# A change to a kernel

A Trainium2 kernel in Tile. Each change is traced through the code before it is run; then its result is given, and at the end why.

## The inputs

From the reference program:

~~~python
D_MODEL = 1024
BATCH = 1
SEQ = 512
DEPTH = 1
CHUNK = 64
N_META = 16
N_HEADS = 8
HEAD_DIM = 64
V_HEAD_DIM = 2 * HEAD_DIM
ATT_QK = N_HEADS * 2 * HEAD_DIM
ATT_V = N_HEADS * V_HEAD_DIM
CONV_CH = D_MODEL
CONV_K = 31
D_FF = 2816
FFN_CONV_K = 3
QB = 128
NEG_INF = -1e30
IN_COLS = 2 * ATT_QK + ATT_V + 2 * CONV_CH + 2 * D_MODEL
MIX_W = D_MODEL
MLSTM_HEADS = 4
MLSTM_DH = 3 * D_MODEL // 32
MLSTM_W = MLSTM_HEADS * MLSTM_DH
LRU_BLOCKS = 6
LRU_BW = D_MODEL // 16
LRU_W = LRU_BLOCKS * LRU_BW
LRU_CONV = 4
RG_C = 8.0
ATT_HEADS = 4
ATT_DH = D_MODEL // 16
ATT_W = ATT_HEADS * ATT_DH
IDX_HEADS = 4
IDX_DIM = 64
TOPK_MAX = 256
Q_BLOCK = CHUNK
D_FF_2 = 11 * D_MODEL // 4
FFN_CONV = 3
EPS = 1e-6
IN_SPLITS = (MLSTM_W, MLSTM_W, MLSTM_W, MLSTM_W, MLSTM_HEADS, MLSTM_HEADS,
             LRU_W, LRU_W,
             ATT_W, ATT_W, ATT_W, IDX_HEADS * IDX_DIM, IDX_DIM, IDX_HEADS)
D_IN = sum(IN_SPLITS)
_drawn_inputs = setup_inputs
def setup_inputs(seed=0):
    out = dict(first_inputs(seed))
    for name, value in second_inputs(seed + 1).items():
        if name != "x":
            out[name + "_2"] = value
    return out
def setup_inputs(seed=0):
    import zlib
    import numpy as np
    out = dict(_drawn_inputs(seed))
    spreads = {}
    factors = {'conv_ln_b': 3.434,
     'b_igate_2': 64.0,
     'b_fgate_2': 22.488,
     'lru_b_a_2': 59.626,
     'lru_b_x_2': 23.119,
     'ffn_conv_b_2': 6.942}
    for name, (base, spread) in spreads.items():
        noise = np.random.default_rng([zlib.crc32(name.encode()), seed]).standard_normal(out[name].shape)
        drawn = base * np.exp(spread * noise) if base else spread * noise
        out[name] = __import__('jax').numpy.asarray(drawn.astype(out[name].dtype))
    for name, factor in factors.items():
        out[name] = (out[name] * factor).astype(out[name].dtype)
    return out
~~~

## The kernel

This version passes the check below. Parts that the changes do not touch are left out, as marked.

~~~python
from contextlib import ExitStack
import concourse.bass as bass
import concourse.tile as tile
from concourse import mybir
from concourse.masks import make_identity
from concourse._compat import with_exitstack
F32 = mybir.dt.float32
F32R = mybir.dt.float32r
BF = mybir.dt.bfloat16
I32 = mybir.dt.int32
AF = mybir.ActivationFunctionType
ALU = mybir.AluOpType
AX = mybir.AxisListType
ADD, SUB, MUL, MAX, MIN = ALU.add, ALU.subtract, ALU.mult, ALU.max, ALU.min
P = 128
D = 1024
KD = D // P
SEQ = 512
NMETA = 16
NT = SEQ + NMETA
Q0 = NMETA - 2
NQ = NT - Q0
FF = 2816
KF = FF // P
CK = 31
# ... lines 26 to 39 left out
TABLES = {AF.Exp: 0, AF.Tanh: 0, AF.Silu: 1, AF.Gelu_apprx_tanh: 2, AF.Sqrt: 3}
# ... lines 41 to 91 left out
class Lane:
    def __init__(self, b, eng, act):
        self.b, self.eng, self.act, self.t, self.table = b, eng, act, 0.0, None
    def cost(self, name, outs, ins, func):
# ... lines 96 to 98 left out
        if self.act:
            c = (0.05 if ps else 0.093) + n * 0.833e-3 + 0.093 * (cols + len(outs) - 1)
            tb = TABLES.get(func)
# ... lines 102 to 125 left out
class Build:
# ... lines 127 to 135 left out
        self.wp = pool("wp", 3)
# ... lines 137 to 142 left out
        self.V, self.S = Lane(self, tc.nc.vector, False), Lane(self, tc.nc.scalar, True)
        self.units1 = units1()
        self.tasks, self.bg, self.feed = [], [], None
# ... lines 146 to 151 left out
    def due(self, *aps):
        return max(self.model.ready(self.model.blocks(a)) for a in aps) - self.pe - self.SLACK
# ... lines 154 to 182 left out
    def nm(self, s):
        self.n += 1
        return f"{s}_{self.n}"
    def slot(self, dt=F32):
        return self.act.tile([P, 2, NT], dt, name=self.nm("act"), tag="act")
    def flat(self, n, dt=F32):
        return self.slot(dt).rearrange("p a n -> p (a n)")[:, :n]
    def psum(self, width, bufs, at_width=1024):
# ... lines 191 to 193 left out
        pool = self.tc.tile_pool(name=f"ps{width}", bufs=2, space=bass.MemoryType.PSUM, reuse_waits="tile")
# ... lines 195 to 197 left out
        return self.reuse("mm", 2, self.ps.tile([P, self.width], F32, name=self.nm("mm"), tag="mm"))
# ... lines 199 to 213 left out
        t = self.ps.tile([P, self.at_width], F32, name=self.nm("at"), tag=f"at{i}", bufs=1)
# ... lines 215 to 228 left out
    def sm(self, cols, tag, dt=F32, bufs=None):
        return self.small.tile([P, cols], dt, name=self.nm(tag), tag=tag, bufs=bufs)
# ... lines 231 to 235 left out
    def mm(self, out, lhsT, rhs, start=True, stop=True):
        n = free(rhs)
        if rhs.dtype == F32:
            c = max(0.213, n * 4 / 2400)
        elif rhs.dtype == F32R:
            c = max(0.107, n / 2400 + 0.003)
        else:
            c = max(0.03, n / 2400)
        self.pe_op(c, out, [lhsT, rhs])
        self.nc.tensor.matmul(out, lhsT, rhs, start=start, stop=stop)
# ... lines 246 to 265 left out
    def load_params(self):
# ... lines 267 to 275 left out
        for name, r in self.PARAMS:
            ap = io[name]
            flat = ap.rearrange("a b -> (a b)") if len(ap.shape) == 2 else (
# ... lines 279 to 289 left out
        i, pt = yield from self.at_get()
# ... lines 291 to 294 left out
    def col(self, name, j, n=1):
        o = self.off[name] + j
        return self.par[:, o : o + n]
# ... lines 298 to 301 left out
        V = self.V
# ... lines 303 to 310 left out
        V = self.V
# ... lines 312 to 316 left out
        V.tensor_tensor(a, y, y, op=MUL)
        V.scalar_tensor_tensor(a, a, -0.5, v, op0=MUL, op1=MUL)
        V.scalar_tensor_tensor(y, a, 1.5, y, op0=ADD, op1=MUL)
# ... lines 320 to 324 left out
        V = self.V
        d, z, z2, s = self.sm(n, "l1d"), self.sm(n, "l1z"), self.sm(n, "l1q"), self.sm(n, "l1s")
        V.tensor_scalar(d, y, 2.0, None, op0=ADD)
        V.reciprocal(d, d)
        V.tensor_tensor(z, y, d, op=MUL)
        V.tensor_tensor(z2, z, z, op=MUL)
# ... lines 331 to 334 left out
        V.tensor_tensor(s, s, z2, op=MUL)
        V.scalar_tensor_tensor(out, s, 2.0, z, op0=ADD, op1=MUL)
# ... lines 337 to 342 left out
        i, pt = yield from self.at_get(first)
# ... lines 344 to 349 left out
        i, pt = yield from self.at_get(first)
# ... lines 351 to 373 left out
        self.S.activation(h, src, AF.Copy, scale=wcol)
# ... lines 375 to 378 left out
        for kind, j in self.units1:
# ... lines 380 to 382 left out
        for nme in ("w_conv_out", "w_out"):
# ... lines 384 to 418 left out
        raw = self.reuse("raw", 3, self.wp.tile([P, 1024], F32, name=self.nm("raw"), tag="raw"))
# ... lines 420 to 487 left out
    def load_x(self):
        nc, io, V, S = self.nc, self.io, self.V, self.S
# ... lines 490 to 493 left out
        xt = [self.flat(D) for _ in range(5)]
        xs = [self.flat(D) for _ in range(5)]
        v = self.sm(5, "xv")
        V.memset(v, 1.0)
        at = (1, 2, 3, 4, 0)
        w8 = self.flat(P)
# ... lines 500 to 520 left out
        def scale(ts, r, g):
            c = slice(512 * g, 512 * g + 512)
# ... lines 523 to 531 left out
        def square(t):
            S.activation(xs[t][: rows[t]], xt[t][: rows[t]], AF.Square, accum_out=v[: rows[t], at[t] : at[t] + 1])
        def prepare():
            S.activation(self.sm(1, "yw"), v[:, 0:1], AF.Sqrt)
# ... lines 536 to 539 left out
            for t in range(4):
# ... lines 541 to 544 left out
                if t == 0:
                    r = yield from inverse(0, 2)
                    for g in range(2):
                        scale((4, 0), r, g)
            r = yield from inverse(2, 3)
            scale((1, 2, 3), r, 0)
# ... lines 551 to 554 left out
            for j in range(2):
                S.activation(self.res[j][:, 0:512], rawv(j), AF.Copy)
            yield self.due(xs[3][:, 0:512])
            yield 4.0
            scale((1, 2, 3), r, 1)
            for j in range(2, 4):
                S.activation(self.res[j][:, 0:512], rawv(j), AF.Copy)
        def parts(p):
            for j in range(p, KD, 2):
# ... lines 564 to 567 left out
                n = self.slot(F32R)
# ... lines 569 to 574 left out
        def raw():
# ... lines 576 to 579 left out
            for j in range(4):
                S.activation(self.res[j][:, 512:], pr[:, j * NMETA : (j + 1) * NMETA], AF.Copy)
            self.at_put(i)
            for j in range(4, KD):
# ... lines 584 to 587 left out
                S.activation(self.res[j], pr[:, :NT], AF.Copy)
# ... lines 589 to 594 left out
        pt = self.mm_ps()
# ... lines 596 to 598 left out
    def lam_col(self):
        nc, io, V = self.nc, self.io, self.V
        t = self.flat(256)[0:1].rearrange("p (a n) -> p a n", n=64)
        for i, nme in enumerate(("lambda_q1", "lambda_k1", "lambda_q2", "lambda_k2")):
            nc.sync.dma_start(t[:, i, :], io[nme])
        pr = self.flat(128)[0:1].rearrange("p (a n) -> p a n", n=64)
        s = self.const.tile([1, 2], F32, name="lams")
        d = self.const.tile([1, 1], F32, name="lamd")
        self.nlam = self.const.tile([P, 1], F32, name="nlam")
        def go():
            V.tensor_tensor(pr[:, 0], t[:, 0], t[:, 1], op=MUL)
            V.tensor_tensor(pr[:, 1], t[:, 2], t[:, 3], op=MUL)
            V.tensor_reduce(s, pr, axis=AX.X, op=ADD)
            yield self.due(s)
            self.S.activation(s, s, AF.Exp)
            yield self.due(s)
            V.tensor_tensor(d, s[:, 1:2], s[:, 0:1], op=SUB)
            V.tensor_scalar(d, d, -(0.8 - 0.6), None, op0=ADD)
            yield self.due(d)
            i, pt = yield from self.at_get()
            self.mm(pt[:, 0:1], self.ones[0:1, :], d)
# ... lines 620 to 636 stand in the diff
            ops.append(lambda: V.tensor_tensor(csum, csum, a, op=ADD))
        return ops
    def attention(self, tp, h, qk, vs, ctx):
# ... lines 640 to 655 stand in the diff
                for m in range(2):
                    mm(pt[:, 512 * m : 512 * m + L], q(m), k(m, 0, L))
                if i == 0:
                    for m in range(2):
                        mm(pt[0:2, 512 * m + 256 : 512 * m + 272], qT[64 * m : 64 * m + 64, 0:2], k(m, 0, 16))
                yield self.due(pt)
                V.memset(pair(pt)[0:64, :, L - 64 : L], NEG)
                if i == 0:
# ... lines 664 to 671 stand in the diff
                self.at_put(i_at)
            else:
                for m in range(2):
                    i_at, pt = yield from self.at_get()
                    mm(pt[:, 248:512], q(m), k(m, 0, 264), True, True)
# ... lines 677 to 684 stand in the diff
            return e, l
        def first():
            for i in range(4):
                while i >= used[0] + 2:
                    yield 0.2
                made.append((yield from softmax(i)))
# ... lines 691 to 697 stand in the diff
            yield self.due(pt)
            S.activation(vt[:, :512], pt[:, :512], AF.Copy)
# ... lines 700 to 712 stand in the diff
                yield self.due(a)
                i_at, pt = yield from self.at_get()
                for t in range(i + 1):
# ... lines 716 to 722 stand in the diff
            def values(i, i_at, pt, aT):
                o = pt[:, 640:768]
# ... lines 725 to 731 stand in the diff
                S.activation(o_sb[:, 1, i * P : (i + 1) * P], ob, AF.Square, accum_out=ss0[:, i : i + 1])
                self.at_put(i_at)
            V.tensor_copy(v16[:, h, :], vt[0:16, 0:P])
            V.tensor_copy(th16[:, h, :], sg[:, 0:2])
            for i in range(4):
                while len(made) <= i:
                    yield 0.1
                e, l = made[i]
                yield self.due(e, l)
                weigh(i, e, l)
                tpos = yield from turn(i, e[:, 0, :])
# ... lines 743 to 757 stand in the diff
                tr(pt[:, i * P : (i + 1) * P], o_sb[:, 1, i * P : (i + 1) * P])
            yield self.due(pt)
            S.activation(o_sb[:, 0, :512], pt[:, :512], AF.Copy, scale=w8)
            self.at_put(i_at)
            yield self.due(o_sb)
            V.scalar_tensor_tensor(ya[:, 2:NQ], sg[:, 2:NQ], 1.0, o_sb[:, 0, :512], op0=ADD, op1=MUL)
        return first(), second()
    def first_queries(self, ctx, xa, yav):
        nc, V, S, mm, tr = self.nc, self.V, self.S, self.mm, self.tr
        sx, v16, th16, w8, _ = ctx
        c = self.const
        mx = c.tile([2, 16], F32, name="xmx")
        s3 = sx.rearrange("p h m k -> p (h m) k")
# ... lines 771 to 777 stand in the diff
        V.tensor_reduce(xl2, s3, axis=AX.X, op=ADD)
        V.reciprocal(xl, xl)
        V.tensor_scalar(xl[:, :, 1], xl[:, :, 1], self.nlam[0:2], None, op0=MUL)
        V.tensor_tensor(s3, s3, xl2[:, :, None].to_broadcast([2, 16, 16]), op=MUL)
        V.tensor_tensor(xa, sx[:, :, 0, :], sx[:, :, 1, :], op=ADD)
        yield self.due(xa)
        i_at, pt = yield from self.at_get()
# ... lines 785 to 792 left out
        for h in range(8):
            mm(po[0:2, h * P : (h + 1) * P], xaT[:, 2 * h : 2 * h + 2], v16[:, h, :])
        yield self.due(po)
        xo, xq = self.flat(D)[0:2], self.flat(D)[0:2]
        S.activation(xo, po[0:2, :], AF.Copy)
# ... lines 798 to 800 left out
        xv = self.sm(8, "xov")
        hv = lambda a: a.rearrange("p (h e) -> p h e", e=P)
        V.tensor_reduce(xv[0:2], hv(xq), axis=AX.X, op=ADD)
        V.tensor_scalar(xv[0:2], xv[0:2], 1.0 / P, 1e-6, op0=MUL, op1=ADD)
        r = self.rsqrt(xv[0:2], 8, p=2)
        V.tensor_tensor(hv(xq), hv(xo), r[0:2, :, None].to_broadcast([2, 8, P]), op=MUL)
        yield self.due(xq)
        i_at, pt = yield from self.at_get()
# ... lines 809 to 811 left out
        xy, xg = self.sm(16, "xy"), self.sm(16, "xg")
        S.activation(xy, pt[:, 0:16], AF.Copy, scale=w8)
# ... lines 814 to 832 left out
    def layer_norm(self, cvv, csum, us):
        V, S, mm = self.V, self.S, self.mm
        V.tensor_scalar(csum, csum, 1.0 / D, None, op0=MUL)
        yield self.due(csum)
        i_at, pt = yield from self.at_get(True)
        for a, b in ((0, 512), (512, NQ)):
            mm(pt[:, a:b], self.ones, csum[:, a:b])
        yield self.due(pt)
        acc = self.slot()
        mu = acc[:, 1, :NQ]
        S.activation(mu, pt[:, :NQ], AF.Copy)
        self.at_put(i_at)
        yield self.due(mu)
        sq = self.slot()
        add, flush = self.sq_sums(acc[:, 0, :NQ], [sq[:, 0, :NQ], sq[:, 1, :NQ]])
        for j in range(9):
            if j < 8:
                V.tensor_tensor(cvv(j), cvv(j), mu, op=SUB)
            if j:
                yield self.due(cvv(j - 1))
                add(cvv(j - 1))
# ... lines 854 to 858 left out
        rB = acc[:, 1, :NQ]
        yield from self.bcast_cols(r, W5, rB, True)
        yield self.due(rB)
        half = self.sm(16, "lnh")
        V.tensor_scalar(half[:, 0:8], self.col("conv_ln_w", 0, 8), 0.5, None, op0=MUL)
        V.tensor_scalar(half[:, 8:16], self.col("conv_ln_b", 0, 8), 0.5, None, op0=MUL)
        def finish(p):
            th = (sq[:, 0, :NQ], sq[:, 1, :NQ], acc[:, 0, :NQ])[p]
            for j in range(p, 8, 3):
                x, t = cvv(j), self.slot(F32R)
# ... lines 869 to 875 left out
                S.activation(t[:, 0, :NQ], x, AF.Copy)
                yield self.due(t)
                V.tensor_tensor(t[:, 1, :NQ], x, t[:, 0, :NQ].bitcast(F32), op=SUB)
# ... lines 879 to 881 left out
    def block1_mix(self, raw):
        nc, tc, io, V, S = self.nc, self.tc, self.io, self.V, self.S
        with ExitStack() as es:
            tp = es.enter_context(tc.tile_pool(name="b1", bufs=2, reuse_waits="tile"))
            cv, ya = [None] * 4, [None] * 4
            cvv = lambda j: cv[j // 2][:, j % 2, :NQ]
            yav = lambda j: ya[j // 2][:, j % 2, :NQ]
            w8 = self.const.tile([P, 1], F32, name="w8")
            cs_v = self.slot()
            csum = cs_v[:, 0, :NQ]
            sx = cs_v[0:2, 1, 0:256].rearrange("p (h m k) -> p h m k", h=8, m=2)
            xa = cs_v[0:2, 1, 256:384].rearrange("p (h k) -> p h k", h=8)
# ... lines 894 to 899 stand in the diff
                V.tensor_scalar(halfw, halfw, 0.5, None, op0=MUL)
                V.tensor_scalar(w8, self.col("subln_w", 0), 0.5 * (1.0 - (0.8 - 0.6)), None, op0=MUL)
                state["params"] = True
                yield 8.0
                yield from self.turn_params(4, self.nset)
            def runner(part):
                for h in range(8):
                    while len(atts) <= h:
                        yield 0.3
                    yield from atts[h][part]
                if part:
                    state["att"] = True
            self.start(raw(), 4.0)
            self.start(params(), 14.0)
            self.start(self.lam_col()(), 12.0)
            self.start(runner(0))
            self.start(runner(1))
            hold = {}
            def glu(s):
                def e_b(p):
                    hold["tb"] = self.slot()
                    S.activation(hold["tb"][:, 0, :NT], p, AF.Tanh, scale=0.5)
                def e_a(p):
                    while len(self.bg) > CK + 2:
                        self.bg.pop(0)()
                    u = tp.tile([P, CK - 1 + NT], F32, name=self.nm("u"), tag="u")
                    nc.gpsimd.memset(u[:, : CK - 1], 0.0)
                    V.scalar_tensor_tensor(u[:, CK - 1 :], hold["tb"][:, 0, :NT], 1.0, p, op0=ADD, op1=MUL)
# ... lines 928 to 934 stand in the diff
                        for u in range(2):
                            kk = k - 2 * u
                            if 0 <= kk < 8:
                                if kk == 0:
                                    ws.append(self.w_take())
                                self.until(lambda: self.xn[kk] is not None)
# ... lines 941 to 946 left out
                    self.one(SEG_ALL, self.xn, e_b)
                    self.one(SEG_ALL, self.xn, e_a)
                if s == 7:
                    self.start(after_conv())
            def head(h, i):
                def e_q(p):
# ... lines 953 to 959 stand in the diff
                    hold["vs"] = self.slot()
                    S.activation(hold["vs"][:, 0, :], p, AF.Copy)
                def e_g(p):
                    S.activation(hold["vs"][:, 1, :NQ], p, AF.Tanh, scale=0.5)
                    atts.append(self.attention(tp, h, hold["qk"], hold["vs"], (sx, v16, th16, w8, yav(h), state)))
                self.one(SEG_ALL if i in (1, 2) else SEG_Q, self.xn, (e_q, e_k, e_v, e_g)[i])
            us = [None] * 8
            def after_conv():
                while self.bg:
                    yield 0.3
                yield from self.layer_norm(cvv, csum, us)
            def first():
                while "heads" not in state:
                    yield 0.3
                yield from self.first_queries((sx, v16, th16, w8, None), xa, yav)
                state["xq"] = True
            self.start(first())
            tg = [None] * 4
            tgv = lambda j: tg[j // 2][:, j % 2, :NQ]
            def gate(j):
                if j % 2 == 0:
                    tg[j // 2] = self.slot()
                self.one(SEG_Q, self.xn, lambda p: S.activation(tgv(j), p, AF.Tanh, scale=0.5))
            for kind, j in self.units1:
                if kind == "u":
                    glu(j)
                elif kind == "g":
# ... lines 987 to 990 left out
            def e_c(p, j):
                V.scalar_tensor_tensor(tgv(j), tgv(j), 1.0, p, op0=ADD, op1=MUL)
                def rest():
                    while "xq" not in state or (j == 7 and "att" not in state):
                        yield 0.3
                    V.scalar_tensor_tensor(yav(j), tgv(j), 0.5, yav(j), op0=MUL, op1=ADD)
                    t = self.slot(F32R)
                    yield self.due(yav(j))
                    self.S.activation(t[:, 0, :NQ], yav(j), AF.Copy)
                    yield self.due(t)
                    V.tensor_tensor(t[:, 1, :NQ], yav(j), t[:, 0, :NQ].bitcast(F32), op=SUB)
# ... lines 1002 to 1004 left out
            acc, sq = self.slot(), self.slot()
            add, flush = self.sq_sums(acc[:, 0, :NQ], [sq[:, 0, :NQ], sq[:, 1, :NQ]])
            self.hn = []
            def e_o(p, j):
                x = self.res[j][:, Q0:NT]
                V.tensor_tensor(x, x, p, op=ADD)
                t = self.slot(F32R)
                self.hn.append(t)
                self.split_scaled(t, x, self.col("norm_ffn_w", j), NQ)
                add(x)
            self.pairs(SEG_H, ms, e_o, have=lambda k: len(ms) > k)
            def stats():
# ... lines 1017 to 1021 left out
                rB = self.rb_tile()[:, :NQ]
# ... lines 1023 to 1036 left out
    def ffn_act(self, tg, tv, g, func):
# ... lines 1038 to 1040 left out
        self.V.tensor_tensor(tg, tg, tv, op=MUL)
        yield self.due(tg)
        self.S.activation(g[:, 0, :SEQ], tg, AF.Copy)
        yield self.due(g)
        self.V.tensor_tensor(g[:, 1, :SEQ], tg, g[:, 0, :SEQ].bitcast(F32), op=SUB)
    def block1_ffn(self):
        nc, tc, io, V, S = self.nc, self.tc, self.io, self.V, self.S
        with tc.tile_pool(name="f1", bufs=2, reuse_waits="tile") as tp:
            gs, ready = [], []
            def conv(x, t, f):
                w = lambda k: self.col("ffn_dw_w", k * 44 + f)
                yield self.due(x)
                S.activation(t, x[:, 2:NQ], AF.Identity, scale=w(2), bias=self.col("ffn_dw_b", f))
# ... lines 1054 to 1056 left out
            for p in range(KF):
                out = []
                def evac(pt, i, p=p, out=out):
                    self.until(lambda: self.rB is not None)
                    x = tp.tile([P, NQ], F32, name=self.nm("fx"), tag=f"fx{i}")
                    V.tensor_tensor(x, pt[:, 256 : 256 + NQ], self.rB, op=MUL)
                    t = tp.tile([P, SEQ], F32, name=self.nm("ft"), tag=f"ft{i}")
# ... lines 1064 to 1066 left out
                    else:
                        g = self.slot(F32R)
# ... lines 1069 to 1084 left out
            V.tensor_tensor(wfp, self.col("norm_final_w", 0, 8), self.col("norm_mix_pre_2", 0, 8), op=MUL)
            wf2 = self.const.tile([P, 8], F32, name="wf2")
            V.tensor_tensor(wf2, self.col("norm_final_w", 0, 8), self.col("norm_final_w", 0, 8), op=MUL)
            self.until(lambda: len(ready) == KF or len(self.tasks) <= 1)
            ss, sqt = self.slot(), self.slot()
# ... lines 1090 to 1092 left out
            def sums():
                if late:
                    j, sq = late.pop()
# ... lines 1096 to 1122 left out
        self.RB = None
        def stats():
# ... lines 1125 to 1135 left out
            RB = self.rb_tile()[:, :SEQ]
# ... lines 1137 to 1174 left out
        V = self.V
# ... lines 1176 to 1182 left out
        V.tensor_tensor(out, out, y, op=ADD)
    def consts2(self, c):
        nc = self.nc
        io, V = self.io, nc.vector
# ... lines 1187 to 1189 left out
        V.tensor_scalar(self.tri, self.maskS, 0.0, None, op0=ALU.is_ge)
# ... lines 1191 to 1194 left out
        for i, nme in enumerate(("b_igate_2", "b_fgate_2")):
# ... lines 1196 to 1210 left out
        for n, nme in enumerate(("lru_w_a_2", "lru_w_x_2")):
# ... lines 1212 to 1222 left out
    def block2_mix(self):
        nc, tc, io, V, S, mm, tr = self.nc, self.tc, self.io, self.V, self.S, self.mm, self.tr
        R = self.R
        halves = lambda t: (t[:, 0, :SEQ], t[:, 1, :SEQ])
        tt = lambda o, a, b, op: V.tensor_tensor(o, a, b, op=op)
        stt = lambda o, a, s, b, op0, op1: V.scalar_tensor_tensor(o, a, s, b, op0=op0, op1=op1)
        v44 = lambda a: a.rearrange("p (t h) -> p t h", h=4)
        pair = lambda pt: pt.rearrange("p (a n) -> p a n", a=2)
        with ExitStack() as es:
            tp = es.enter_context(tc.tile_pool(name="b2", bufs=3, reuse_waits="tile"))
            cst = es.enter_context(tc.tile_pool(name="b2c", bufs=1, reuse_waits="tile"))
            g16 = lambda n: cst.tile([P, 16], F32, name=n)
            B = {}
# ... lines 1236 to 1289 left out
            def scores():
                for t in (1, 2, 3):
                    L = P * (t + 1)
                    sc = scs[t] = tp.tile([P, SEQ], F32, name=self.nm("sc"), tag="sc")
# ... lines 1294 to 1325 left out
            def lrus():
                yield from wait("sp")
                st = []
                for i in range(3):
# ... lines 1330 to 1345 left out
                    for q, (a, pt) in enumerate(ats):
                        yield self.due(pt)
                        S.activation((tr_, ti)[q], pt, AF.Tanh, scale=0.5, bias=self.hb[:, 3 * q + i : 3 * q + i + 1])
                        self.at_put(a)
                    S.activation(d, tr_, AF.Exp, scale=spm[:, i : i + 1], bias=spm[:, i : i + 1])
                    S.activation(tr_, tr_, AF.Tanh, scale=sp2[:, i : i + 1], bias=sp2[:, i : i + 1])
                    yield self.due(ti)
                    stt(ti, ti, 1.0, xc, ADD, MUL)
                    yield self.due(d)
                    stt(ti, d, 1.0, ti, ADD, MUL)
                for _, tr_, _, _ in st:
                    S.activation(tr_, tr_, AF.Sqrt, scale=0.25)
                for i, (xc, tr_, ti, d) in enumerate(st):
                    yield self.due(tr_)
                    tt(ti, ti, tr_, MUL)
# ... lines 1361 to 1364 left out
                gl = B["lg"]
                for g in gl:
                    S.activation(g, g, AF.Gelu_apprx_tanh)
                for i, (xc, _, _, _) in enumerate(st):
                    g = gl[i]
                    yield self.due(g, xc)
                    tt(xc, xc, g, MUL)
                    yield self.due(xc)
                    x = self.slot(F32R)
                    S.activation(x[:, 0, :SEQ], xc, AF.Copy)
                    yield self.due(x)
                    tt(x[:, 1, :SEQ], xc, x[:, 0, :SEQ].bitcast(F32), SUB)
# ... lines 1377 to 1379 left out
            def memory(h):
                i, pt = yield from self.at_get()
                mm(pt[:, 0:512], self.ident[0:4, h : h + 1].to_broadcast([4, P]), self.M)
                yield self.due(pt)
                MB, MBm = halves(self.slot())
                S.activation(MB, pt[:, 0:512], AF.Copy)
                tt(MBm.rearrange("p (t n) -> p t n", n=P), pt[:, 0:512].rearrange("p (t n) -> p t n", n=P),
                   self.maskS[:, None, :].to_broadcast([P, 4, P]), ADD)
                self.at_put(i)
                ks = [(c, d) for hh, c, d in km if hh == h]
                wa = self.flat(1024)
                wb = MB[:, 0:256]
                wv = {0: wa[:, 0:512], 1: wa[:, 512:896], 2: wb, 3: wa[:, 896:1024]}
                def prod(s, o):
                    for n, (c, d) in enumerate(ks):
                        mm(o, d[:, s * P : s * P + P], B["mq"][c][:, s * P : SEQ], n == 0, n == len(ks) - 1)
                    ac = aa[:, 4 * s + h : 4 * s + h + 1]
                    S.activation(wv[s][:, 0:P], MBm[:, s * P : s * P + P], AF.Exp, scale=-1.0, bias=ac)
                    if s < 3:
                        S.activation(wv[s][:, P:], MB[:, s * P + P : SEQ], AF.Exp, scale=-1.0, bias=ac)
                yield self.due(MBm)
                late = None
                for group in ((0,), (1, 3), (2,), ()):
# ... lines 1403 to 1411 left out
                    if late:
                        li, lpt, lplaces = late
                        yield self.due(lpt, *[wv[s] for s in lplaces])
                        for s in lplaces:
                            tt(wv[s], wv[s], lplaces[s], MUL)
# ... lines 1417 to 1422 left out
                for t in range(4):
                    for s in range(t + 1):
                        mm(po[:, t, :], wv[s][:, (t - s) * P : (t - s) * P + P], B["va"][s // 2][:, s % 2, h, :],
# ... lines 1426 to 1428 left out
                for q in range(2):
                    S.activation(nums[q][:, :, h, :], po[:, 2 * q : 2 * q + 2, :], AF.Copy)
                self.at_put(i)
            def memories():
                yield from wait("gates")
                yield from wait("va")
                for _ in range(2):
                    nums.append(self.flat(776).rearrange("p (t h e) -> p t h e", t=2, e=97))
                heads = list(range(4))
                def stream():
                    while heads:
                        h = heads.pop(0)
# ... lines 1441 to 1447 left out
                for q in range(2):
                    dn = nums[q][:, :, :, 96]
                    v2 = lambda a: a[:, 8 * q : 8 * q + 8].rearrange("p (t h) -> p t h", h=4)
                    stt(v2(den), dn, -1.0, dn, MUL, MAX)
                    sq = self.flat(768).rearrange("p (t h e) -> p t h e", t=2, e=96)
                    S.activation(sq, nums[q][:, :, :, 0:96], AF.Square)
                    yield self.due(sq)
                    V.tensor_reduce(v2(ss), sq, axis=AX.X, op=ADD)
                tt(den, den, em, MAX)
                V.reciprocal(rd, den)
                tt(ss, ss, rd, MUL)
                tt(ss, ss, rd, MUL)
                V.tensor_scalar(ss, ss, 1.0 / 96, 1e-6, op0=MUL, op1=ADD)
                r = self.rsqrt(ss, 16)
                tt(rd, rd, r, MUL)
                yield from wait("mo")
                ha = []
                for q in range(2):
                    o = self.flat(768).rearrange("p (t h e) -> p t h e", t=2, e=96)
                    scl = rd[:, 8 * q : 8 * q + 8].rearrange("p (t h o) -> p t h o", h=4, o=1)
                    tt(o, nums[q][:, :, :, 0:96], scl.to_broadcast([P, 2, 4, 96]), MUL)
                    of = o.rearrange("p t h e -> p t (h e)")
                    for c0, c1, mo in ((0, 128, B["mo"][0]), (128, 384, B["mo"][1])):
                        stt(of[:, :, c0:c1], mo[:, 2 * q : 2 * q + 2], 1.0, of[:, :, c0:c1], ADD, MUL)
# ... lines 1472 to 1474 left out
                for c in range(3):
# ... lines 1476 to 1478 left out
                    yield self.due(pt)
                    x = self.slot(F32R)
                    S.activation(x[:, 0, :SEQ], pt[:, :SEQ], AF.Copy, scale=self.wn[:, c : c + 1])
                    yield self.due(x)
                    stt(x[:, 1, :SEQ], pt[:, :SEQ], self.wn[:, c : c + 1], x[:, 0, :SEQ].bitcast(F32), MUL, SUB)
# ... lines 1484 to 1490 stand in the diff
                yield from wait(f"aq{hp}")
                yield from wait(f"ak{hp}")
                if t:
                    yield from wait(f"mask{t}")
                L = P * (t + 1)
                yield self.due(B["aq"][hp], B["ak"][hp], self.mbs)
                i, pt = yield from self.at_get()
                o = pt[:, :L]
                mm(o, B["aq"][hp][r64, t * P : t * P + P], B["ak"][hp][r64, :L], True, t == 0)
                if t:
                    mm(o, self.identb, self.mbs[:, 512 * (t - 1) : 512 * (t - 1) + L], False, True)
# ... lines 1502 to 1520 stand in the diff
                yield self.due(eT)
# ... lines 1522 to 1533 stand in the diff
                    yield from sparse(n)
                    flags.add(f"sp{n}")
            def sparse_out():
                for c in range(2):
                    for n in range(16):
                        if STEPS[n][1] // 2 == c:
                            yield from wait(f"sp{n}")
                    yield self.due(osb[0])
                    i, pt = yield from self.at_get()
                    for t in range(4):
                        tr(pt[:, t * P : t * P + P], osb[0][:, t, c * P : c * P + P])
                    x = self.slot(F32R)
                    h = x[:, 0, :SEQ]
                    yield self.due(pt)
                    S.activation(h, pt[:, :SEQ], AF.Copy)
                    yield self.due(x)
                    tt(x[:, 1, :SEQ], pt[:, :SEQ], h.bitcast(F32), SUB)
                    self.at_put(i)
                    hc[6 + c] = x
            R2 = lambda q, shp: R[:, 2 * q : 2 * q + 2].rearrange("p (t o) -> p t o", o=1).to_broadcast(shp)
            def done(name, o):
                self.until(lambda: self.RB is not None)
                RB = self.RB
                kind, n = name[:2], name[2:]
                if name == "idx":
                    B["ik"], B["gT"] = halves(self.slot())
                    tt(B["gT"][64:76], o[64:76], RB[64:76], MUL)
                    tt(B["ik"][0:64], o[0:64], RB[0:64], MUL)
                    tt(B["ik"][64:128], o[0:64], RB[0:64], MUL)
                    self.start(gates(), 4.0)
                elif kind in ("iq", "mq", "aq", "ak", "lg"):
                    n = int(n)
                    if n % 2 == 0:
                        B[name] = halves(self.slot())
# ... lines 1568 to 1574 stand in the diff
                    n = int(n)
                    lx[n] = tp.tile([P, 3 + SEQ], F32, name=self.nm("lx"), tag="lx", bufs=5)
                    nc.gpsimd.memset(lx[n][:, 0:3], 0.0)
                    tt(lx[n][:, 3:], o, RB, MUL)
                elif kind == "mk":
                    for ci, (h, c) in enumerate(self.combos):
                        if c == int(n):
                            if len(km) % 2 == 0:
                                B["ks"] = halves(self.slot())
                            d = B["ks"][len(km) % 2]
                            stt(d, o, self.kmask[:, ci : ci + 1], RB, MUL, MUL)
# ... lines 1586 to 1590 left out
            def done_tok(name, t, p0):
                q, u = t // 2, t % 2
                cp = lambda o, i: S.activation(o, i, AF.Copy, scale=R[:, t : t + 1])
                if name == "av":
                    if t == 0:
                        B["av"] = self.flat(1024).rearrange("p (t e) -> p t e", e=256)
                    cp(B["av"][:, t], p0)
                elif name == "t0":
                    if t == 0:
                        B["va"] = [self.flat(776).rearrange("p (t h e) -> p t h e", t=2, e=97) for _ in range(2)]
                        for x in B["va"]:
                            nc.gpsimd.memset(x[:, :, :, 96:97], 1.0)
                    va = B["va"]
                    cp(va[q][:, u, 0:2, 0:96], p0[:, 0:192].rearrange("p (h e) -> p h e", e=96))
                    cp(va[q][:, u, 2, 0:64], p0[:, 192:256])
                elif name == "t1":
                    if t == 0:
                        B["mo"] = [B["lg2"][1].rearrange("p (t e) -> p t e", t=4)]
                    va = B["va"]
                    cp(va[q][:, u, 2, 64:96], p0[:, 0:32])
                    cp(va[q][:, u, 3, 0:96], p0[:, 32:128])
                    cp(B["mo"][0][:, t], p0[:, 128:256])
                else:
                    if t == 0:
                        B["mo"].append(self.flat(1024).rearrange("p (t e) -> p t e", t=4))
                    cp(B["mo"][1][:, t], p0)
                if t == 3:
                    if name == "t2":
                        for x in B["mo"]:
                            S.activation(x, x, AF.Tanh, scale=0.5)
# ... lines 1621 to 1629 left out
            while n < len(U):
# ... lines 1631 to 1641 left out
                elif U[n][1] == "tok":
                    pts = [self.mm_ps(), self.mm_ps()]
                    ws = [self.w_take(), self.w_take()]
                    for t in range(4):
                        o = pts[t % 2][:, t // 2 * 256 : t // 2 * 256 + 256]
                        for k in range(8):
# ... lines 1648 to 1650 left out
                            mm(o, xs(0), wh[:, k % 4, :], k == 0, False)
                            mm(o, xs(0), wl[:, k % 4, :], False, False)
                            mm(o, xs(1), wh[:, k % 4, :], False, k == 7)
# ... lines 1654 to 1661 left out
            acc, sq = self.slot(), self.slot()
            adds, flushes = [], []
            for h in range(2):
                cols = slice(HALF * h, HALF * h + HALF)
# ... lines 1666 to 1669 left out
            def e_m(p, j, half):
                if half == 0 and j % 2 == 0:
                    mix.extend(halves(self.slot()))
                cols = slice(HALF * half, HALF * half + HALF)
                S.activation(mix[j][:, cols], p, AF.Copy, scale=self.col("norm_mix_post_2", j))
# ... lines 1675 to 1690 left out
    def post_norm(self, half, acc, sq, mix, flush):
        V, S = self.V, self.S
        cols = slice(HALF * half, HALF * half + HALF)
        s1, rB, sqs = acc[:, 0, cols], acc[:, 1, cols], [sq[:, q, cols] for q in range(2)]
        def scale(out):
# ... lines 1696 to 1700 left out
        if half == 0:
            S.activation(self.sm(1, "yw"), self.ones[:, 0:1], AF.Sqrt)
        yield self.due(*sqs)
        flush()
        yield from scale(rB)
        self.normed = half
        add, flush = self.sq_sums(s1, sqs)
        def rest(j, x, t):
            w = self.col("norm_ffn_pre_2", j)
# ... lines 1710 to 1717 left out
        todo = []
# ... lines 1719 to 1737 left out
    def block2_ffn(self, out):
        nc, tc, io, V, S, mm, tr = self.nc, self.tc, self.io, self.V, self.S, self.mm, self.tr
        with tc.tile_pool(name="f2", bufs=2, reuse_waits="tile") as tp:
# ... lines 1741 to 1888 left out
    raw = b.load_x()
# ... lines 1890 to 1921 left out
~~~

## The check

Each version is built for the chip and then run in the instruction-level simulator with its race detector on. The run must end, and the outputs must be finite and agree with the reference within bounds. A version can fail by a data race, a semaphore race, a deadlock, NaN or inf, wrong values, a read of memory that it has not written, or a refusal by the build. The simulator fills memory that was never written with NaN and refuses most reads of bytes that still belong to an earlier tile. Tile gives a tile its slot at its first write; tiles of one tag take their slots in the order in which the code first writes them, while other ready work may be reordered; a deadlock over slots is found when the kernel is built.

## Change 1, to the kernel above

~~~diff
--- before.py
+++ after.py
@@ -620,17 +620,13 @@
             V.tensor_copy(self.nlam, pt[:, 0:1])
             self.at_put(i)
         return go
-    def conv_ops(self, j, u, a, b, csum):
+    def conv_ops(self, j, u, a, csum):
         V = self.V
         w = lambda k: self.col("conv_dw_w", k * 8 + j)
-        ops = [
-            lambda: V.tensor_scalar(a, u[:, 0:NQ], w(0), self.col("conv_dw_b", j), op0=MUL, op1=ADD),
-            lambda: V.tensor_scalar(b, u[:, 1 : 1 + NQ], w(1), None, op0=MUL),
-        ]
-        for k in range(2, CK):
-            d = a if k % 2 == 0 else b
-            ops.append(lambda k=k, d=d: V.scalar_tensor_tensor(d, u[:, k : k + NQ], w(k), d, op0=MUL, op1=ADD))
-        ops.append(lambda: V.tensor_tensor(a, a, b, op=ADD))
+        self.S.activation(a, u[:, 0:NQ], AF.Identity, scale=w(0), bias=self.col("conv_dw_b", j))
+        ops = []
+        for k in range(1, CK):
+            ops.append(lambda k=k: V.scalar_tensor_tensor(a, u[:, k : k + NQ], w(k), a, op0=MUL, op1=ADD))
         if j == 0:
             ops.append(lambda: V.tensor_copy(csum, a))
         else:
@@ -640,16 +636,16 @@
         V, S, mm, tr = self.V, self.S, self.mm, self.tr
         sx, v16, th16, w8, ya, state = ctx
         qT, kT, vT, sg = qk[:, 0, :], qk[:, 1, :], vs[:, 0, :], vs[:, 1, :]
-        made, used = [], [0]
+        made, used, l0 = [], [0], self.sm(4, "l0", bufs=4)
         k = lambda m, a, b: kT[64 * m : 64 * m + 64, a:b]
         pair = lambda pt: pt.rearrange("p (a n) -> p a n", a=2)
         def softmax(i):
             L = 144 + 128 * i
             q = lambda m: qT[64 * m : 64 * m + 64, 2 + 128 * i : 130 + 128 * i]
-            mx, nb, l = self.sm(2, "mx"), self.sm(2, "nb"), self.sm(2, "ll")
+            nb, l = self.sm(2, "nb"), self.sm(1, "ll")
             e = self.slot()
             def ex(m, sv):
-                S.activation(e[:, m, :L], sv, AF.Exp, bias=nb[:, m : m + 1], scale=0.125, accum_out=l[:, m : m + 1])
+                S.activation(e[:, m, :L], sv, AF.Exp, bias=nb[:, m : m + 1], accum_out=l if m else l0[:, i : i + 1])
             yield self.due(qT)
             if i < 3:
                 i_at, pt = yield from self.at_get()
@@ -664,8 +660,7 @@
                     V.tensor_copy(sx[:, h, :, :], pair(pt)[0:2, :, 256:272])
                     if h == 7:
                         state["heads"] = True
-                V.tensor_reduce(mx, pair(pt)[:, :, :L], axis=AX.X, op=MAX)
-                V.tensor_scalar(nb, mx, -0.125, None, op0=MUL)
+                V.tensor_reduce(nb, pair(pt)[:, :, :L], axis=AX.X, op=MAX, negate=True)
                 yield self.due(nb)
                 for m in range(2):
                     ex(m, pt[:, 512 * m : 512 * m + L])
@@ -677,8 +672,7 @@
                     mm(pt[:, 512:776], q(m), k(m, 264, 528), True, True)
                     yield self.due(pt)
                     V.memset(pt[0:64, 712:776], NEG)
-                    V.tensor_reduce(mx[:, m : m + 1], pt[:, 248:776], axis=AX.X, op=MAX)
-                    V.tensor_scalar(nb[:, m : m + 1], mx[:, m : m + 1], -0.125, None, op0=MUL)
+                    V.tensor_reduce(nb[:, m : m + 1], pt[:, 248:776], axis=AX.X, op=MAX, negate=True)
                     yield self.due(nb)
                     ex(m, pt[:, 248:776])
                     self.at_put(i_at)
@@ -691,7 +685,7 @@
         def second():
             yield self.due(vT)
             i_at, pt = yield from self.at_get()
-            vt = tp.tile([P, 640], F32, name=self.nm("vt"), tag="vt")
+            vt = state["vt"][h % 2]
             for t in range(4):
                 tr(pt[:, t * P : (t + 1) * P], vT[:, t * P : (t + 1) * P])
             tr(pt[0:16, 512:640], vT[:, 512:528])
@@ -700,13 +694,12 @@
             S.activation(vt[0:16, 512:640], pt[0:16, 512:640], AF.Copy)
             self.at_put(i_at)
             o_sb = self.slot()
-            rl0, ss0 = self.sm(4, "rl0"), self.sm(4, "ss0")
+            ss0 = self.sm(4, "ss0")
             def weigh(i, e, l):
                 L = 144 + 128 * i
-                rl, kap = self.sm(2, "rl"), self.sm(1, "kap")
+                rl, kap = self.sm(1, "rl"), self.sm(1, "kap")
                 V.reciprocal(rl, l)
-                V.scalar_tensor_tensor(kap, l[:, 0:1], rl[:, 1:2], self.nlam, op0=MUL, op1=MUL)
-                V.tensor_copy(rl0[:, i : i + 1], rl[:, 0:1])
+                V.scalar_tensor_tensor(kap, l0[:, i : i + 1], rl, self.nlam, op0=MUL, op1=MUL)
                 V.scalar_tensor_tensor(e[:, 0, :L], e[:, 1, :L], kap, e[:, 0, :L], op0=MUL, op1=ADD)
             def turn(i, a):
                 L = 144 + 128 * i
@@ -716,7 +709,7 @@
                     tr(pt[:, t * P : (t + 1) * P], a[:, t * P : (t + 1) * P])
                 tr(pt[0:16, 512:640], a[:, L - 16 : L])
                 yield self.due(pt)
-                aT = tp.tile([P, 640], F32, name=self.nm("aT"), tag="aT")
+                aT = state["aT"][i % 2]
                 S.activation(aT[:, : (i + 1) * P], pt[:, : (i + 1) * P], AF.Copy)
                 S.activation(aT[0:16, 512:640], pt[0:16, 512:640], AF.Copy)
                 return i_at, pt, aT
@@ -725,7 +718,7 @@
                 yield self.due(aT)
                 for t in range(i + 1):
                     mm(o, aT[:, t * P : (t + 1) * P], vt[:, t * P : (t + 1) * P], t == 0, False)
-                mm(o, aT[0:16, 512:640], vt[0:16, (i + 1) * P : (i + 2) * P], False, True)
+                mm(o, aT[:, 512:640], vt[:, (i + 1) * P : (i + 2) * P], False, True)
                 yield self.due(pt)
                 ob = o_sb[:, 0, i * P : (i + 1) * P]
                 S.activation(ob, o, AF.Copy)
@@ -743,15 +736,18 @@
                 yield from values(i, *tpos)
                 used[0] = i + 1
             yield self.due(ss0)
-            v = self.sm(4, "ssv")
+            v, rl0 = self.sm(4, "ssv"), self.sm(4, "rl0")
+            V.reciprocal(rl0, l0)
             V.tensor_tensor(v, rl0, rl0, op=MUL)
             V.tensor_tensor(v, v, ss0, op=MUL)
             V.tensor_scalar(v, v, 1.0 / P, 1e-6, op0=MUL, op1=ADD)
             r = self.rsqrt(v, 4)
             sc = self.sm(4, "sc")
             V.tensor_tensor(sc, r, rl0, op=MUL)
-            o3 = lambda q: o_sb[:, q, :512].rearrange("p (t e) -> p t e", e=P)
-            V.tensor_tensor(o3(1), o3(0), sc[:, :, None].to_broadcast([P, 4, P]), op=MUL)
+            yield self.due(sc)
+            for i in range(4):
+                b = slice(i * P, (i + 1) * P)
+                S.activation(o_sb[:, 1, b], o_sb[:, 0, b], AF.Copy, scale=sc[:, i : i + 1])
             yield self.due(o_sb)
             i_at, pt = yield from self.at_get()
             for i in range(4):
@@ -771,7 +767,7 @@
         V.tensor_reduce(mx, s3, axis=AX.X, op=MAX)
         V.tensor_tensor(s3, s3, mx[:, :, None].to_broadcast([2, 16, 16]), op=SUB)
         yield self.due(s3)
-        S.activation(s3, s3, AF.Exp, scale=0.125)
+        S.activation(s3, s3, AF.Exp)
         yield self.due(s3)
         xl = c.tile([2, 8, 2], F32, name="xl")
         xl2 = xl.rearrange("p h m -> p (h m)")
@@ -894,6 +890,10 @@
             th16 = self.const.tile([P, 8, 2], F32, name="th16")
             v16 = self.flat(8 * P)[0:16].rearrange("p (h e) -> p h e", e=P)
             atts, state = [], {}
+            for nme in ("vt", "aT"):
+                state[nme] = [tp.tile([P, 640], F32, name=f"{nme}{q}", tag=f"{nme}{q}", bufs=1) for q in range(2)]
+                for x in state[nme]:
+                    nc.gpsimd.memset(x[:, 512:640], 0.0)
             def params():
                 yield from self.turn_params(0, 4)
                 halfw = self.col("conv_dw_w", 0, 8 * CK)
@@ -928,7 +928,7 @@
                     if s % 2 == 0:
                         cv[s // 2] = self.slot()
                     self.until(lambda: "params" in state)
-                    self.bg.extend(self.conv_ops(s, u[:, Q0:], cvv(s), hold["tb"][:, 1, :NQ], csum))
+                    self.bg.extend(self.conv_ops(s, u[:, Q0:], cvv(s), csum))
                 if s == 0:
                     pts, ws = [self.mm_ps(), self.mm_ps()], []
                     for k in range(10):
@@ -953,7 +953,7 @@
                     if h % 2 == 0:
                         ya[h // 2] = self.slot()
                     hold["qk"] = self.slot()
-                    S.activation(hold["qk"][:, 0, :NQ], p, AF.Copy)
+                    S.activation(hold["qk"][:, 0, :NQ], p, AF.Copy, scale=0.125)
                 def e_k(p):
                     S.activation(hold["qk"][:, 1, :], p, AF.Copy)
                 def e_v(p):
@@ -1484,7 +1484,7 @@
                     self.at_put(i)
                     hc[c] = x
             STEPS = [(t, h) for t in range(4) for h in range(4)]
-            osb, todo = [], list(range(16))
+            osb, todo, ets = [], list(range(16)), []
             def sparse(n):
                 t, hd = STEPS[n]
                 hp, r64 = hd // 2, slice(64 * (hd % 2), 64 * (hd % 2) + 64)
@@ -1502,19 +1502,20 @@
                 yield self.due(pt)
                 if t == 0:
                     V.memset(o[0:64, L - 64 :], NEG)
-                mx, nb, l, rl = (self.sm(1, x, bufs=5) for x in ("smx", "snb", "sll", "srl"))
-                V.tensor_reduce(mx, o, axis=AX.X, op=MAX)
-                V.tensor_scalar(nb, mx, -0.125, None, op0=MUL)
+                nb, l, rl = (self.sm(1, x, bufs=5) for x in ("snb", "sll", "srl"))
+                V.tensor_reduce(nb, o, axis=AX.X, op=MAX, negate=True)
                 yield self.due(nb)
                 e = tp.tile([P, 3 + SEQ], F32, name=self.nm("e"), tag="lx", bufs=5)
-                S.activation(e[:, :L], o, AF.Exp, bias=nb, scale=0.125, accum_out=l)
+                S.activation(e[:, :L], o, AF.Exp, bias=nb, accum_out=l)
                 self.at_put(i)
                 yield self.due(l, e[:, :L])
                 i, pt = yield from self.at_get()
                 for k in range(t + 1):
                     tr(pt[:, k * P : k * P + P], e[:, k * P : k * P + P])
                 yield self.due(pt)
-                eT = self.flat(SEQ)
+                while not ets:
+                    yield 0.1
+                eT = ets.pop()
                 S.activation(eT[:, :L], pt[:, :L], AF.Copy)
                 self.at_put(i)
                 V.reciprocal(rl, l)
@@ -1522,12 +1523,14 @@
                 i, pt = yield from self.at_get()
                 for k in range(t + 1):
                     mm(pt[:, 0:64], eT[:, k * P : k * P + P], B["av"][:, k, 64 * hd : 64 * hd + 64], k == 0, k == t)
+                ets.append(eT)
                 yield self.due(pt)
                 V.tensor_scalar(osb[0][:, t, 64 * hd : 64 * hd + 64], pt[:, 0:64], rl, None, op0=MUL)
                 self.at_put(i)
             def sparses():
                 yield from wait("av")
                 if not osb:
+                    ets.extend(halves(self.slot()))
                     osb.append(self.flat(1024).rearrange("p (t e) -> p t e", e=256))
                 while todo:
                     n = todo.pop(0)
@@ -1568,7 +1571,10 @@
                         if n == 0:
                             B[kind] = []
                     B[kind].append(B[f"{kind}{n - n % 2}"][n % 2])
-                    tt(B[kind][-1], o, RB, MUL)
+                    if kind == "aq":
+                        stt(B[kind][-1], o, 0.125, RB, MUL, MUL)
+                    else:
+                        tt(B[kind][-1], o, RB, MUL)
                     if name == "iq1":
                         self.start(scores_when(), 0.8)
                 elif kind == "lx":
~~~

### Trace

1. Hunks, in order.
 - `conv_ops`: drops `b`. Tap 0 becomes an ACT Identity issued at once, taps 1..30 form one DVE chain on `a`, and the second half of `tb` goes unused.
 - `attention`/`softmax`: new `l0` [P,4], tag "l0", bufs 4. `ll` shrinks to one column, `mx` goes, Exp loses its 0.125, and both max reductions take `negate=True`.
 - `second`: `vt` and `aT` become persistent tiles `state["vt"][h % 2]` and `state["aT"][i % 2]`. The tail matmul goes from K=16 to K=128, `rl0` becomes one late reciprocal, and the final scaling moves to four ACT copies.
 - `first_queries`: Exp loses its scale.
 - `block1_mix`: four tiles vt0, vt1, aT0, aT1, bufs 1, with columns 512:640 set to zero on GpSimd. The `conv_ops` call loses an argument, and `e_q` gains scale 0.125.
 - `sparse`: the same 0.125 and negate treatment. `eT` comes from a two-entry list `ets`, halves of one "act" slot, and `aq` is scaled by 0.125.

2. Convolution values. Tap 0 gives `a = u*w(0) + conv_dw_b`, and k = 1 .. 15 .. 30 each add `u[:, k : k + NQ] * w(k)`. That is 31 taps with the bias once, as before. `w(0)` reads the column that `params` halves, and the call follows `self.until(lambda: "params" in state)`, so the halving is issued earlier. Scale and bias are [P,1] SBUF columns, which ACT takes as pointer operands. With `b` gone, nothing printed reads `hold["tb"][:, 1]`. Values close.

3. Does the op count still agree with `while len(self.bg) > CK + 2`? CK + 2 = 33. Before, one channel queued 2 + 29 + 1 + 1 = 33, so popping to 33 left exactly the previous channel. Now it queues 30 + 1 = 31. With channels 0 and 1 pending at s=2, popping to 33 leaves 31 of channel 1 and 2 of channel 0: the k=30 tap, which reads u(0), and the csum copy. Tag "u" keeps its default of two buffers, so u(2) needs u(0)'s slot while a reader of u(0) is still to be issued.

4. Does this overwrite u(0) or lock up? A tile's release depends on all its accessors, including k=30, so the GpSimd memset of u(2) waits for that tap and no stale bytes can be read. For a cycle, k=30 would have to depend on u(2). It reads u(0), `w(30)` and `a` of channel 0, all written earlier in the code. Its neighbour ahead on DVE, the `scalar_tensor_tensor` into u(2), is not ready, and other ready work may be scheduled before it.
 First-write order within "act" must also be tried. cv[1] is now first written by the ACT tap of channel 2, after u(2). The csum copy, possibly the first write of `cs_v`, comes after it. The chain is k=30, release u(0), u(2), cv[1], csum: acyclic, since k=30 takes no new slot. At s=7 the remainder is again one tap and one sum. The mismatch costs time, and the step closes on that acyclic chain.

5. Attention scale. `e_q` writes q/8, so scores, `nb = -max` and the Exp argument are all in units of s/8. `V.memset(..., NEG)` at -1e30 still gives exp 0. `sx` is copied from the same scaled scores, and `first_queries` drops its own 0.125, so the scale enters once. `negate` must negate the result after the max. The wrapper in `Lane` is left out and the Trainium skill does not say more about that argument, so a small refusal risk stays open.

6. `l0`. For i = 0..3, `ex(0, ...)` fills column i and `ex(1, ...)` fills `l`. `weigh` forms `l0[:, i] * (1/l) * nlam`, the earlier kap. After i=3 all four columns are written before `V.reciprocal(rl0, l0)`. The guard `while i >= used[0] + 2` lets the next head run only i=0 and 1 before its `second` starts, so about two `l0` tiles are live against four buffers. Closed.

7. `vt`, `aT`. Who writes rows 16..127 of columns 512:640, now read by `mm(o, aT[:, 512:640], vt[:, (i + 1) * P : (i + 2) * P], ...)`? The GpSimd memset does, over all 128 partitions, before any head is queued. ACT later writes only `[0:16, 512:640]` and `[:, : (i + 1) * P]`, at most column 512, so the zeros survive reuse. At i=0 the zeros meet vt columns 128:256, at i=2 columns 384:512, at i=3 columns 512:640. The first two are written by `vt[:, :512]`, the last by memset plus rows 0..15. All are finite, so no 0*NaN arises.
 Reuse of `aT[i % 2]` and `vt[h % 2]` is an ordinary write after read on one tile, which the automatic dependencies order. Four 2560-byte buffers replace two tags of two, the same space. The matmul still accumulates in the group started by t == 0.

8. Final scaling. `sc` is complete before the four copies. Each reads `o_sb[:, 0, b]` and writes `o_sb[:, 1, b]`, whose earlier square is dead once `ss0` is accumulated. `o3` has no later printed use. Closed.

9. Sparse scale. `stt(B[kind][-1], o, 0.125, RB, MUL, MUL)` has one PSUM input, `o`; the earlier `tt` used the same `o` and `RB`. Masked scores now receive `mbs` without the factor 1/8, which makes a negative mask stronger. `mbs` is built in left-out lines.

10. `ets`. The first `sparses` to see an empty `osb` adds two [P,512] halves, and L is at most 512. `eT` is fully written in `:L` before the matmuls, and goes back after they are issued, so a later ACT write waits for PE reads by dependency. Can streams lock up? A stream waits in `while not ets` holding an at buffer, while a holder of `eT` needs `at_get` before `ets.append(eT)`. Among these streams alone, a lock needs every at buffer held by such waiters, hence two more streams than at buffers. With two streams none ever waits. The starts of `sparses` and the at count are left out, so this stays a possibility and not a finding. The "act" slot is held longer, but it replaces one or more transient slots.

11. Weighing. No certain fault emerges. The riskiest new access is the reuse of a "u" slot with the k=30 tap outstanding, closed by the release on all accessors and the acyclic chain of step 4. Next are the `ets` wait under at buffers (D) and the unseen `negate` wrapper (H). The forecast is that the version passes.

Verdict before the run: it passes the check (chance of passing: 73 in 100).

### Result

The version deadlocked.

~~~text
DeadlockException: Deadlock detected!
Tile u_430_3427 (needed by I-3428, InstMemset from kernel.py::926) is waiting for a slot of tag 'u' of pool 'b1' (bufs=2); all of that tag's slots are held by u_311_2529, u_368_2970.
Tile raw_438_3503 (needed by I-3504, InstDMACopy from kernel.py::422) is waiting for a slot of tag 'raw' of pool 'wp' (bufs=3); all of that tag's slots are held by raw_406_3237, raw_419_3335, raw_432_3438.
Tile mm_437_3496 (needed by I-3497, InstMatmult from kernel.py::245) is waiting for a slot of tag 'mm' of pool 'ps1024' (bufs=2); all of that tag's slots are held by mm_418_3328, mm_431_3431.
If the tiles on a line above must be live at the same time, raise bufs= for their tag or give some of them another tag.
  line 1924, in kernel: with _tile.TileContext(nc) as tc:
~~~

## Trying a fix

Step 3 already found this: `CK + 2` stayed at 33 while a channel shrank to 31 operations. The memset I-3428 of u_430_3427 is issued before the k=30 tap on the tile two channels back, so u_311_2529 and u_368_2970 hold both slots.

~~~diff
--- before.py
+++ after.py
@@ -921,5 +921,5 @@
                     S.activation(hold["tb"][:, 0, :NT], p, AF.Tanh, scale=0.5)
                 def e_a(p):
-                    while len(self.bg) > CK + 2:
+                    while len(self.bg) > CK:
                         self.bg.pop(0)()
                     u = tp.tile([P, CK - 1 + NT], F32, name=self.nm("u"), tag="u")
~~~

With the limit at 31, only the previous channel's 30 taps and one sum stay queued, so every reader of the u tile two back is issued before the new memset. The raw and mm waits should clear with it. Remaining risks are the act slots, since tap 0 now first writes cv earlier, and the `ets` wait in the second block, which this deadlock may have hidden. The old equality of the limit and one channel's operations being restored weighs in favour. Chance of passing: 74 in 100.

The patched version passed the check.

The pass confirms that draining to one channel's 31 operations removes the deadlock; the patched version was not run on a chip. The patch cures the fault and keeps every part of change 1. It gives up only the leeway to leave two operations of an older channel queued. The pass does not show which instruction the late tap stood behind, nor test the rest of the change alone. No other printed drain uses `CK + 2`.

## Why change 1 failed

The rule: with `bufs=2`, every reader of `u(s-2)` must be scheduled before the first write of `u(s)` can get its slot. Issuing those readers earlier in the code secures this; a reader issued later depends on the scheduler moving it ahead. Before change 1 the drain limit equalled one channel's operations exactly, so the loop emptied the channel two back before its slot was asked for. What held the late tap behind the blocked writes is not named by the message; likely it was Vector work such as the `scalar_tensor_tensor` that fills the new `u`.

On a chip. The build stops while the instructions are being ordered, so no program exists and nothing reaches a chip.

The trace in hindsight. Step 3 found the real mismatch, and step 4 closed it wrongly. It said that "other ready work may be scheduled before it" and took for granted that the late tap would be moved ahead of the blocked writes. The listed chain covered data and slot dependencies only, and that sentence set the issue order aside without proof.

The printed code showed the danger: `self.bg.pop(0)()` emits the tap only when popped, and the loop stops directly before `u = tp.tile(...)` and its memset. The old total, equal to the limit, showed what `CK + 2` was for, so "The mismatch costs time" was unsupported.

Step 11 repeated the error by calling the slot reuse closed. The `ets` wait of step 10 and the `negate` arguments stand unchanged in the patched version, so neither brought the failure.

To carry over. When a change alters how many deferred operations an item queues, recount every threshold that drains the queue before a slot is reused. Issue the last reader of the old tile before the first write of the new one. A reader issued later may still be moved ahead, but not where its engine keeps the written order.
